# A change to a kernel

A Trainium2 kernel in raw Bass. Each change is traced through the code before it is run; then its result is given, and at the end why.

## The inputs

From the reference program:

~~~python
D_MODEL = 1024
BATCH = 1
SEQ = 1024
DEPTH = 2
MEM_LEN = 256
A_HEADS = 8
A_HEAD_DIM = 64
IDX_HEADS = 4
IDX_DIM = 64
TOPK_MAX = 256
B_HEADS = 4
B_QK_DIM = 64
B_V_DIM = 2 * B_QK_DIM
MIX_WIDTH = A_HEADS * A_HEAD_DIM + B_HEADS * B_V_DIM
MEM_HEADS = 4
MEM_HEAD_DIM = D_MODEL // MEM_HEADS
D_FF = 2816
CONV_WIDTH = 3
ROPE_THETA = 500000.0
ROPE_FRACTION = 4
Q_BLOCK = 128
EPS = 1e-6
SPLITS = (A_HEADS * A_HEAD_DIM, A_HEAD_DIM, A_HEAD_DIM,
          IDX_HEADS * IDX_DIM, IDX_DIM, IDX_HEADS,
          2 * B_HEADS * B_QK_DIM, 2 * B_HEADS * B_QK_DIM, B_HEADS * B_V_DIM)
IN_WIDTH = sum(SPLITS)
kernel_name = 'hybrid_dsa_diffattn_convglu_trunk'
_drawn_inputs = setup_inputs
def setup_inputs(seed: int = 0) -> dict:
    key = jax.random.key(seed)
    ks = jax.random.split(key, 24)
    f32 = jnp.float32
    def nrm(k, shape, scale):
        return jax.random.normal(k, shape, f32) * scale
    def gain(k, shape):
        return 1.0 + 0.02 * jax.random.normal(k, shape, f32)
    offset = jax.random.randint(ks[2], (BATCH, 1), 0, 1024, dtype=jnp.int32)
    positions = offset + jnp.arange(SEQ, dtype=jnp.int32)[None, :]
    return {
        'x': nrm(ks[0], (BATCH, SEQ, D_MODEL), 1.0),
        'mem': nrm(ks[1], (BATCH, MEM_LEN, D_MODEL), 1.0),
        'positions': positions,
        'mix_norm_g': gain(ks[3], (DEPTH, D_MODEL)),
        'w_in': nrm(ks[4], (DEPTH, D_MODEL, IN_WIDTH), D_MODEL ** -0.5),
        'lambda_q1': nrm(ks[5], (DEPTH, B_QK_DIM), 0.1),
        'lambda_k1': nrm(ks[6], (DEPTH, B_QK_DIM), 0.1),
        'lambda_q2': nrm(ks[7], (DEPTH, B_QK_DIM), 0.1),
        'lambda_k2': nrm(ks[8], (DEPTH, B_QK_DIM), 0.1),
        'diff_norm_g': gain(ks[9], (DEPTH, B_V_DIM)),
        'w_out': nrm(ks[10], (DEPTH, MIX_WIDTH, D_MODEL), MIX_WIDTH ** -0.5),
        'mem_attn_norm_g': gain(ks[11], (DEPTH, D_MODEL)),
        'mem_norm_g': gain(ks[12], (DEPTH, D_MODEL)),
        'w_q_mem': nrm(ks[13], (DEPTH, D_MODEL, D_MODEL), D_MODEL ** -0.5),
        'w_kv_mem': nrm(ks[14], (DEPTH, D_MODEL, 2 * D_MODEL), D_MODEL ** -0.5),
        'w_o_mem': nrm(ks[15], (DEPTH, D_MODEL, D_MODEL), D_MODEL ** -0.5),
        'ffn_norm_g': gain(ks[16], (DEPTH, D_MODEL)),
        'w_gate_up': nrm(ks[17], (DEPTH, D_MODEL, 2 * D_FF), D_MODEL ** -0.5),
        'conv_w': nrm(ks[18], (DEPTH, CONV_WIDTH, D_FF), CONV_WIDTH ** -0.5),
        'conv_b': nrm(ks[19], (DEPTH, D_FF), 0.02),
        'w_down': nrm(ks[20], (DEPTH, D_FF, D_MODEL), D_FF ** -0.5),
        'final_norm_g': gain(ks[21], (D_MODEL,)),
    }
def setup_inputs(seed=0):
    import zlib
    import numpy as np
    out = dict(_drawn_inputs(seed))
    spreads = {}
    factors = {'diff_norm_g': 3.555,
     'mem_attn_norm_g': 8.0,
     'mem_norm_g': 8.0,
     'ffn_norm_g': 3.036,
     'conv_b': 4.238,
     'final_norm_g': 2.742}
    for name, (base, spread) in spreads.items():
        noise = np.random.default_rng([zlib.crc32(name.encode()), seed]).standard_normal(out[name].shape)
        drawn = base * np.exp(spread * noise) if base else spread * noise
        out[name] = __import__('jax').numpy.asarray(drawn.astype(out[name].dtype))
    for name, factor in factors.items():
        out[name] = (out[name] * factor).astype(out[name].dtype)
    return out
~~~

## The kernel

This version passes the check below. Parts that the changes do not touch are left out, as marked.

~~~python
from contextlib import ExitStack
import math
import numpy as np
import concourse.bass as bass
from concourse import mybir
DEPTH, T, D, MEM, F = 2, 1024, 1024, 256, 2816
P = 128
KC = D // P
NB = T // P
HALF = 512
A_HEADS, DH, I_HEADS, B_HEADS = 8, 64, 4, 4
TOPK = 256
# ... lines 13 to 22 left out
R_RA1, R_RA2, R_IQ = 0, W_RA, 2 * W_RA
R_VA = R_IQ + W_IQ
R_KB = R_VA + W_VA
R_RB1 = R_KB + 8 * REST
R_RB2 = R_RB1 + W_RB
R_QB = R_RB2 + W_RB
R_QA = R_QB + 8 * REST
C_VB = R_QA + 8 * REST
IN_W = C_VB + B_HEADS * P
G_MIX, G_MQ, G_MK, G_FF, G_DIFF = 0, 8, 16, 24, 32
G_CB, G_CW, G_LAM = 33, 33 + NF, 33 + 4 * NF
G_W = G_LAM + 4 * DH
def weight_units():
    u = [("ra", i, KC, W_RA) for i in range(2)] + [("iq", 0, KC, P), ("iq", 1, KC, W_IQ - P), ("va", 0, KC, W_VA)]
    u += [("kb", i, KC, P) for i in range(3)] + [("rb", i, KC, W_RB) for i in range(2)] + [("qb", i, KC, P) for i in range(3)]
    u += [("vb", (p, h), KC // 2, 2 * P) for p in range(2) for h in range(2)]
    u += [("qa", i, KC, P) for i in range(3)]
    u += [("out", m, KC, P) for m in range(KC)]
    u += [("qm", m, KC, P) for m in range(KC)]
    u += [("om", m, KC, P) for m in range(KC)]
    u += [("gate", 0, KC, P), ("up", 0, KC, P)]
    for g, n in enumerate(FG):
        u += [("down", (g, m), n, P) for m in range(KC)]
    return u
UNITS = weight_units()
U = len(UNITS)
U_AT = {(k, i): n for n, (k, i, _, _) in enumerate(UNITS)}
F0 = [2 * DN]
OM, DOWN = U_AT["om", 0], U_AT["down", (0, 0)]
PRODUCTS = [("B22", "a"), ("B11", "b"), ("X3", "a"), ("X4", "b"), ("X1", "c"), ("X6", "a"), ("X7", "b")]
NPR = len(PRODUCTS)
NQ = NPR * (NF - 1)
ND = NPR * DN
NW = NQ + ND
DN_SUMS = 2 * DN
DN_PRODUCTS = [("B22",), ("B11",), ("B12", "B22", -1), ("B21", "B11", -1), ("B11", "B12", 0), ("B21", "B22", 0), ("B11", "B22", 1)]
DN_ADDS = [[(0, 0, -1), (1, 1, 1)], [(0, 0, 1), (1, 1, -1)], [(0, 1, 1)], [(1, 0, 1)], [(1, 1, -1)], [(0, 0, -1)], [(0, 0, 1), (1, 1, -1)]]
DN_FIRST = (0, 1, NPR - 1)
SUMS = [0, 1, 4, 5, 6]
BLOCKS_AT = {m: [("X6", m)] for m in range(4)}
BLOCKS_AT.update({m: [("X4", m - 4), ("X3", m - 4)] for m in range(4, 7)})
BLOCKS_THEN = [[("X4", 3), ("X3", 3)], [("X1", k) for k in range(4)], [("X7", k) for k in range(4)]]
BLOCKS = sum((BLOCKS_AT[m] for m in range(7)), []) + sum(BLOCKS_THEN, [])
NBL = len(BLOCKS)
N_EARLY = sum(len(BLOCKS_AT[m]) for m in range(7))
def blocks_until(b):
    i = BLOCKS.index(b)
    return i + 1 + KC * (i >= N_EARLY)
RAW_FIRST = [b for b in BLOCKS if b[0] in ("X1", "X3", "X4")]
SUM_FIRST = [b for b in BLOCKS if b[0][0] == "X"]
CHUNK_AT = [4, 5, 0, 1, 2, 3]
CHUNK_STEP = {4 * DN: [0, 1], 5 * DN + 6: [2, 3], 6 * DN + 4: [4, 5]}
def parts(n):
    kind, _, kc, _ = UNITS[n]
    return [range(0, kc // 2), range(kc // 2, kc)] if kind == "out" else [range(kc)]
def splits(n, part=-1):
    return sum(len(parts(i % U)) for i in range(n)) + range(len(parts(n % U)))[part] + 1
N_PROJ = U_AT["qa", 2] + 1
FIRST_ROW = {"ra": R_RA1, "iq": R_IQ, "va": R_VA, "kb": R_KB, "rb": R_RB1, "qb": R_QB, "qa": R_QA}
TILES = [n for n in range(N_PROJ) if UNITS[n][0] != "vb"]
TILE_ROW = {}
for _n in TILES:
    TILE_ROW[_n] = FIRST_ROW[UNITS[_n][0]] + sum(UNITS[_m][3] for _m in TILES if _m < _n and UNITS[_m][0] == UNITS[_n][0])
FROM_PSUM = ("qb", "qa")
def section(n):
    return U_AT[UNITS[n][0], 1] + 1 if UNITS[n][0] in ("ra", "rb") else n + 1
def section_tiles(n):
    return TILES.index(n) + 1
TILES_OF = {m: [r for r, n in enumerate(TILES) if section(n) == m] for m in range(N_PROJ + 1)}
VW_AFTER = U_AT["kb", 0]
MEM_AFTER = U_AT["iq", 1]
I_BLOCKS = {U_AT["kb", 0]: [7, 6], U_AT["kb", 1]: [5, 4], U_AT["kb", 2]: [3, 2]}
I_LAST = U_AT["kb", 2]
ROUNDS = {n: 2 for n in range(I_LAST + 2, N_PROJ)}
ROUNDS[section(U_AT["rb", 0])] = 1
for _n in (U_AT["rb", 1], U_AT["vb", (0, 0)], U_AT["vb", (0, 1)], U_AT["vb", (1, 1)]):
    ROUNDS[_n] = 3
STEPS = [(h, NB - 1 - i if h % 2 else i) for h in range(B_HEADS) for i in range(NB)]
STEP_AT = {step: u for u, step in enumerate(STEPS)}
POOL_SPLITS = range(U_AT["qb", 0], N_PROJ + 1)
# ... lines 103 to 110 stand in the diff
def b_events():
    ev = []
    steps = STEPS
    for u in range(len(steps) + 3):
        if u < len(steps):
            ev += [("S", *steps[u], 0), ("S", *steps[u], 1)]
        ev += [("KV", j) for j in KV_B.get(u, [])]
        if u >= 3:
            ev.append(("V", *steps[u - 3]))
        if 2 <= u < len(steps) + 2:
            ev.append(("T", *steps[u - 2]))
    return ev
def a_units():
    return [(qb, g) for qb in reversed(range(NB)) for g in range(2)]
def layer_jobs(l):
    j = []
    for n in range(N_PROJ):
        kind, i, _, _ = UNITS[n]
        if kind != "vb":
            j.append(("unit", n))
        elif i[1] == 0:
            j += [("VB", i[0], 0), ("VB", i[0], 1)]
        j += [("ssq", 0), ("ssqc", 0)] * (n == 0) + [("TVW",)] * (n == VW_AFTER)
        j += [("TM0", 0), ("TM0", 1)] * (l == 0 and n == MEM_AFTER)
        j += [("I", qb, h) for qb in I_BLOCKS.get(n, []) for h in range(I_HEADS)]
    j += b_events()[:-B_LATE] + a_events()
    j += [("unit", U_AT["out", m]) for m in range(KC)]
    for kind, i in MEMORY:
        if kind == "qm":
            j.append(("unit", U_AT["qm", i]))
        else:
            j += [("ssqc", 1)] if kind == "ssqc" else [(kind, i, 0), (kind, i, 1)]
    j += [("unit", U_AT["om", m]) for m in range(KC)]
    j += [("unit", U_AT["gate", 0]), ("ssq", 2), ("unit", U_AT["up", 0])]
    for f in range(1, NF):
        j += [("GU", f), ("GUc", f)]
    j += [("D", p, i) for p in range(NPR) for i in range(2)]
    j += [("unit", n) for n in range(DOWN, len(UNITS))]
    return j
OUT_ORDER = [5, 6, 7, 4, 0, 1, 2, 3]
MEMORY = [("qm", 0), ("ssqc", 1), ("qm", 1), ("qm", 2), ("SM", 0), ("qm", 3), ("qm", 4), ("SM", 1), ("qm", 5), ("qm", 6), ("qm", 7)]
MEMORY += [("TM", 0), ("SM", 2), ("VM", 0), ("TM", 1), ("SM", 3), ("VM", 1), ("TM", 2), ("TM", 3), ("VM", 2), ("VM", 3)]
def a_events():
    un = a_units()
    ev = []
    for v in range(len(un) + 2):
        done = v // 2 - 1 if v % 2 and v >= 3 else None
        scores = [("SA", *un[v], i) for i in range(4)] if v < len(un) else []
        turned = a_transposes(*un[v - 1]) if 1 <= v <= len(un) else []
        ev += [("KV", j) for j in KV_A.get(v, [])]
        if v == 0:
            late = b_events()[-B_LATE:]
            ev += scores[:1] + late[:2] + scores[1:3] + late[2:]
        else:
            ev += scores[:3]
        if v == 2:
            ev += [("TB", h) for h in range(2, B_HEADS)]
        if done is not None:
            ev.append(("VA", un[2 * done][0]))
        ev += turned[:1] + scores[3:] + turned[1:]
        if v == 1:
            ev += [("TB", h) for h in range(2)]
    return ev
def a_transposes(qb, g):
    return [("TA", qb, g, k) for k in range(0, qb + 1, 2)]
JOBS = [(0, "X", tb) for tb in range(NB)] + [(l, *job) for l in range(DEPTH) for job in layer_jobs(l)]
JOBS += [(DEPTH - 1, "Y", 0), (DEPTH - 1, "ssqc", 3)] + [(DEPTH - 1, "Y", tb) for tb in range(1, NB)]
J = {name: n for n, name in enumerate(JOBS)}
assert len(J) == len(JOBS)
SETS = 4
N_POOL = 3
FIRST_SEL = (B_HEADS - 1) * NB + 4
assert FIRST_SEL > B_STEPS[-1] + 1
BY_VEC, BY_ACT = SEL[:3], SEL[3:]
TAB_STEPS = 12
REFUSED = 16384.0
NORMS = 3
def program(nc, x, mem, pos, cols, gfin, w_in, w_out, w_q, w_kv, w_o, w_gu, w_dn, ident_in, vecs_in, cmask_in, h_spill, qk_spill, v_spill, cs_spill, act_spill, xm_spill, kv_spill, rows_sum, cols_sum, out):
    f32, f32r, i32, i16, u16, u8, i8 = (mybir.dt.float32, mybir.dt.float32r, mybir.dt.int32, mybir.dt.int16, mybir.dt.uint16, mybir.dt.uint8, mybir.dt.int8)
    ALU, ACT, AX = mybir.AluOpType, mybir.ActivationFunctionType, mybir.AxisListType
    ctx = ExitStack()
    with ctx:
# ... lines 193 to 409 left out
        def wait_full(eng, job, l=None):
            eng.wait_ge(full[J[name(job, l)] % SETS], J[name(job, l)] // SETS + 1)
# ... lines 412 to 534 left out
                wait_full(eng, ("VA", qb + 1))
            dst, src = pt_a[:, 1 - g, k:k + nk, :].rearrange("p k q -> p (k q)"), bank(job)[:, 0:nk * HALF]
            ins = nc.vector.tensor_copy(dst, src) if by_vector(job) else nc.scalar.activation(dst, src, mybir.ActivationFunctionType.Copy)
            ins.then_inc(drained_of(job), 1)
        block = ctx.enter_context(nc.Block())
        @block.sync
        def _(sp):
            def spill(r):
                n, slot = TILES[r], r % 2
                rows, r0 = rows_of(r), TILE_ROW[n]
                after(sp, qhi_done, r + 1)
                sp.dma_start(qk_spill[0, r0:r0 + rows.stop, :], t_hi[slot][rows, :].bitcast(f32)).then_inc(hi_out[slot], 16)
                after(sp, qlo_done, r + 1)
                sp.dma_start(qk_spill[1, r0:r0 + rows.stop, :], t_lo[slot][rows, :].bitcast(f32)).then_inc(lo_out[slot], 16)
            def wait_spilled(n_tiles):
                for slot in range(2):
                    after(sp, hi_out[slot], 16 * ((n_tiles - slot + 1) // 2))
                    after(sp, lo_out[slot], 16 * ((n_tiles - slot + 1) // 2))
            def load(dst, p0, part, first_rows, heads, done, t):
                for row, n, d in zip(first_rows, (HALF_ROT, HALF_ROT, REST), (0, HALF_ROT, 2 * HALF_ROT)):
                    sp.dma_start(dst[p0 + d:p0 + d + n, :, t].bitcast(f32),
                                 qk_spill[part, row:row + n * heads, t].rearrange("(c r) t -> r c t", r=n)).then_inc(done, 16)
            def load_queries(dst, first_rows, heads, done, t=slice(0, T)):
                for part in range(2):
                    load(dst, DH * part, part, first_rows, heads, done, t)
            def load_keys(dst, first_rows, heads, done):
                for part in range(2):
                    for half in range(2):
                        load(dst[part], DH * half, part, first_rows, heads, done, slice(0, T))
            def load_index():
                after(sp, spill_dma, 16 * KC)
                after(sp, xlo_done, KC)
                sp.wait_ge(rstd_ready, 2 * now["layer"] + 1)
                wait_spilled(4)
                rows, late = (R_RA1 + HALF_ROT, R_RA2 + HALF_ROT, R_IQ + REST), min(I_BLOCKS[VW_AFTER]) * P
                load_keys([k_idx[:, part:part + 1, :] for part in range(2)], (R_RA1, R_RA2, R_IQ), 1, idx_dma)
                load_queries(q_idx[:, :, :], rows, I_HEADS, idx_dma, slice(late, T))
                load_queries(q_idx[:, :, :], rows, I_HEADS, idx_rest, slice(SEL[0] * P, late))
            def load_head(h):
                load_head_keys(h)
                load_head_queries(h)
            def load_head_queries(h):
                k = h % 2
                load_queries(q_b[k][:, :, :], (R_RB1 + 16 * h, R_RB2 + 16 * h, R_QB + 2 * REST * h), 2, stack_dma[k])
            def load_head_keys(h):
                k = h % 2
                load_keys([k_b[k][:, part, :, :] for part in range(2)], (R_RA1 + 48 + 16 * h, R_RA2 + 48 + 16 * h, R_KB + 2 * REST * h), 2,
                          stack_dma[k])
            def load_values(h):
                sp.dma_start(v_pair[:, h % 2, :], v_spill[h, :, :]).then_inc(v_dma[h % 2], 16)
            def load_sparse(h0, h1, done):
                load_queries(q_a[:, h0:h1, :], (R_RB1 + 64 + 8 * h0, R_RB2 + 64 + 8 * h0, R_QA + REST * h0), h1 - h0, done)
            def load_memory_weights(f):
                c0 = P * f
                sp.dma_start(fr[f % 2][:, :].rearrange("p (k c) -> p k c", c=P),
                             w_kv[now["layer"], :, c0:c0 + P].rearrange("(k p) c -> p k c", p=P)).then_inc(fr_dma[f % 2], 16)
            def memory_done(f):
                wait_drained(sp, ("KV", 2 * f))
                wait_drained(sp, ("KV", 2 * f + 1))
                sp.dma_start(kv_spill[f, :, :], kv_st[:, f % 2, :]).then_inc(kv_out[f % 2], 16)
                if f + 2 < 2 * KC:
                    load_memory_weights(f + 2)
            def load_later_head(h):
                wait_full(sp, ("S", *STEPS[(h - 1) * NB - 1], 1))
                load_head(h)
                wait_full(sp, ("V", *STEPS[(h - 1) * NB - 1]))
                load_values(h)
            def first_memory_loads():
                wait_lows(sp, now["layer"] * U + N_PROJ - 1)
                for f in range(2):
                    load_memory_weights(f)
                wait_full(sp, ("unit", N_PROJ - 1))
                sp.wait_ge(xm_out, 16 * DEPTH)
                for b in range(2):
                    sp.dma_start(xm[b][:, :], xm_spill[now["layer"], b, :, :]).then_inc(xm_dma, 16)
            def attention_loads():
                wait_spilled(NR)
                load_head(1)
                for f in range(0, 2):
                    memory_done(f)
                load_later_head(2)
# ... lines 616 to 622 stand in the diff
                after(sp, thr_done, 1)
# ... lines 624 to 630 stand in the diff
                wait_sum(sp, NPR * f - 1)
            def load_pair(f):
                for tile, c0 in zip(gu_raw[f % 2], (P * f, F + P * f)):
                    sp.dma_start(tile[:, :].rearrange("p (k c) -> p k c", c=P),
                                 w_gu[now["layer"], :, c0:c0 + P].rearrange("(k p) c -> p k c", p=P)).then_inc(gu_dma[f % 2], 16)
            def store_act(f):
                after(sp, ga_done, f + 1)
                sp.dma_start(act_spill[f, :, :], cv[:, f % 2, :]).then_inc(act_out[f % 2], 16)
            def load_act(c):
                sp.dma_start(chunk_at(2, c), act_spill[F0[0] + c, :, :]).then_inc(act_in[c], 16)
            def load_quad(b):
                first, a = DN * (b[1] == "2"), HALF * (b[2] == "2")
                for k in range(2):
                    f = first + 4 * k
                    sp.dma_start(quad_blocks(b, k), act_spill[f:f + 4, :, a:a + HALF].rearrange("f p t -> p f t")).then_inc(quad_dma[b][k], 16)
            def load_down_weights(n):
                l, (p, j) = now["layer"], divmod(n, DN)
                r0, r1 = slice(P * j, P * j + P), slice(P * (DN + j), P * (DN + j) + P)
                left, right = slice(0, HALF), slice(HALF, D)
                src = (rows_sum[l, r0, left], rows_sum[l, r0, right], w_dn[l, r0, left], w_dn[l, r1, right],
                       cols_sum[l, r0, :], cols_sum[l, r1, :], w_dn[l, r0, left])[p]
                sp.dma_start(down_weights(n), src).then_inc(dw_dma[n % 4], 16)
                if p == NPR - 1:
                    after(sp, ddiff_done, max(j - 3, 0))
                    sp.dma_start(down_second(n), w_dn[l, r1, right]).then_inc(d2_dma[n % 4], 16)
            def copy_weights(m):
                l, r, c = now["layer"], slice(P * m, P * m + P), slice(2 * P * m, 2 * P * m + 2 * P)
                sp.dma_start(rows_sum[l, r, :], w_dn[l, r, :]).then_inc(pre_copy, 16)
                sp.dma_start(cols_sum[l, c, :], w_dn[l, c, 0:HALF]).then_inc(pre_copy, 16)
            def down_loads():
                after(sp, pre_sum, 16 * 2 * KC)
                for n in range(4):
                    load_down_weights(n)
                for k in range(2):
                    after(sp, act_out[k], 16 * DN)
                wait_product(sp, NQ - 6)
                load_quad("B22")
                store_act(NF - 2)
                for n in range(4, ND):
                    after(sp, plo_done, NQ + n - 3)
                    load_down_weights(n)
                    if n == 5:
                        wait_product(sp, NQ - 3)
                        load_quad("B11")
                    if n == 9:
                        store_act(NF - 1)
                    if n == 11:
                        load_quad("B12")
                    if n == 17:
                        load_quad("B21")
                    if n == 3 * DN:
                        for k in range(2):
                            after(sp, act_out[k], 8 * NF)
                        for c in range(2):
                            load_act(c)
                    if n == 5 * DN + 2:
                        after(sp, dsum_done, 5 * DN - DN_SUMS)
                        for c in range(2, 4):
                            load_act(c)
                    if n == 6 * DN + 1:
                        after(sp, dsum_done, 6 * DN - DN_SUMS)
                        for c in range(4, 6):
                            load_act(c)
            def load_pairs():
                wait_lows(sp, now["layer"] * U + DOWN - 1)
                load_pair(1)
                for f in range(1, NF - 1):
                    pair_used(f)
                    if f + 2 < NF:
                        load_pair(f + 2)
                    store_act(f - 1)
            for tb in range(NB):
                sp.dma_start(tok_in[:, tb, :], x[0, tb * P:(tb + 1) * P, :]).then_inc(x_dma[tb], 16)
            for g in range(DEPTH * U):
                l, n = divmod(g, U)
                kind, i, kc, c = UNITS[n]
                now["layer"] = l
                s = g % 2
                if kind == "down":
                    grp, col = i
# ... lines 711 to 731 left out
                if n == N_PROJ + 2:
                    wait_drained(sp, ("S", *STEPS[-1], 1))
# ... lines 734 to 853 left out
        def _(act):
# ... lines 855 to 907 left out
            def evacuate_t(h, qb):
# ... lines 909 to 911 left out
                if u > 3:
                    wait_full(act, ("V", *STEPS[u - 4]))
                A(pt_b[:, 0:qb + 1, c * P:(c + 1) * P], bank(job)[:, 0:(qb + 1) * P].rearrange("p (k q) -> p k q", q=P),
                  ACT.Copy).then_inc(drained_of(job), 1)
            def evacuate_v(h, qb):
# ... lines 917 to 919 left out
                if u > 3:
                    wait_drained(act, ("V", *STEPS[u - 4]))
# ... lines 922 to 966 left out
            for l in range(DEPTH):
# ... lines 968 to 1043 left out
                for ev in b_events()[:-B_LATE]:
                    if ev[0] == "S" and ev[3] == 1:
                        h, qb = ev[1], ev[2]
                        u, n = STEP_AT[h, qb], (qb + 1) * P
                        for c in range(2):
                            wait_drained(act, ("S", h, qb, c))
                            A(exps(2 * u + c)[:, 0:n], exps(2 * u + c)[:, 0:n], ACT.Exp, scale=-1.0, bias=nbb[:, u % 2, c:c + 1],
                              accum_out=smb[:, u % 2, c:c + 1]).then_inc(exb_done, 1)
                    elif ev[0] == "S" and STEP_AT[ev[1], ev[2]] - 1 in B_STEPS:
# ... lines 1053 to 1057 left out
                def root_heads():
                    for step in STEPS[-4:]:
# ... lines 1060 to 1277 left out
        def _(dve):
# ... lines 1279 to 1384 left out
            for l in range(DEPTH):
# ... lines 1386 to 1566 left out
                for u in range(B_HEADS * NB + 1):
                    if u == 1:
                        after(dve, v_out, 16)
                    if u < B_HEADS * NB:
                        for j in KV_B.get(u - 1, []):
                            keep_memory(j)
                    if u < B_HEADS * NB:
                        h, qb = STEPS[u]
                        n = (qb + 1) * P
                        for c in range(2):
                            job = ("S", h, qb, c)
# ... lines 1578 to 1583 left out
                    if u:
                        w = (STEPS[u - 1][1] + 1) * P
# ... lines 1586 to 1599 left out
                    if u == B_HEADS * NB:
                        for j in KV_B.get(u - 1, []):
# ... lines 1602 to 1622 left out
                for ev in a_events():
                    v = units.index((ev[1], ev[2])) if ev[0] in ("SA", "TA") else None
                    if ev[0] == "SA":
# ... lines 1626 to 1641 left out
                        if qb - 1 in SEL and first <= 4 * g + i < first + 5:
                            if (v, i) == (0, first):
                                wait_full(dve, ("T", *STEPS[-1]))
# ... lines 1645 to 1915 left out
        def _(pe):
# ... lines 1917 to 2004 left out
            for l in range(DEPTH):
# ... lines 2006 to 2057 left out
                for ev in b_events()[:-B_LATE]:
# ... lines 2059 to 2062 left out
                    if ev[0] == "S":
# ... lines 2064 to 2261 left out
~~~

## The check

Each version is built for the chip and then run in the instruction-level simulator with its race detector on. The run must end, and the outputs must be finite and agree with the reference within bounds. A version can fail by a data race, a semaphore race, a deadlock, NaN or inf, wrong values, a read of memory that it has not written, or a refusal by the build. The simulator fills memory that was never written with NaN and refuses most reads of bytes that still belong to an earlier tile.

## Change 1, to the kernel above

~~~diff
--- before.py
+++ after.py
@@ -103,8 +103,8 @@
 B_STEPS = [u for u, (_, qb) in enumerate(STEPS) if qb < NB // 2][:32 - sum(ROUNDS.values())]
 B_LATE = 3
 KV_JOBS = 4 * KC
-KV_B = {2: [0, 1], 3: [2, 3], 12: [4], 13: [5], 14: [6], 15: [7], 16: [8], 17: [9], 18: [10], 19: [11], 28: [12], 29: [13], 30: [14], 31: [15]}
-KV_A = {1: [16, 17, 18], 2: [19, 20, 21], 8: [22, 23], 10: [24, 25], 12: [26, 27], 16: [28, 29, 30, 31]}
+KV_B = {2: [0, 1], 3: [2, 3], 10: [4], 11: [5], 12: [6], 13: [7], 14: [8], 15: [9], 16: [10], 17: [11], 18: [12], 19: [13], 28: [14], 29: [15], 30: [16], 31: [17]}
+KV_A = {1: [18, 19, 20], 2: [21, 22, 23], 8: [24, 25], 10: [26, 27], 12: [28, 29], 16: [30, 31]}
 assert sorted(sum(KV_B.values(), []) + sum(KV_A.values(), [])) == list(range(KV_JOBS))
 KV_SLOT = (N_PROJ + 1) % 2
 assert U % 2 == 0
@@ -616,7 +616,7 @@
                 for f in range(2, 4):
                     memory_done(f)
                 load_later_head(3)
-                for f in range(4, 6):
+                for f in range(4, 7):
                     memory_done(f)
                 load_sparse(0, 4, qa_dma)
                 load_sparse(4, 7, qa_dma)
@@ -624,7 +624,7 @@
                 load_keys([k_a[:, part:part + 1, :] for part in range(2)], (R_RA1 + 40, R_RA2 + 40, R_VA + W_KA), 1, qa_dma)
                 after(sp, ab_ready, B_HEADS * NB - 2)
                 load_sparse(7, 8, qa_last)
-                for f in range(6, 2 * KC):
+                for f in range(7, 2 * KC):
                     memory_done(f)
             def pair_used(f):
                 after(sp, plo_done, NPR * (f - 1) + 5)
~~~

### Trace

1. Hunks in order.
 - `KV_B`: the memory jobs of iterations 12..19 (4..11) become jobs 4..13 in iterations 10..19, and 28..31 now carry 14..17. It touches PE job order, `fr`, `kv_st` and the drains.
 - `KV_A`: starts at 18 and ends with `[30, 31]`.
 - `range(4, 6)` becomes `range(4, 7)`: `memory_done(6)` moves ahead of the sparse loads on the sync queue.
 - `range(6, 2 * KC)` becomes `range(7, 2 * KC)`.

2. Counts. `KV_JOBS` is 4*8 = 32. `KV_B` lists 0..3, 4..13 and 14..17, so 18 jobs. `KV_A` lists 18..20, 21..23, 24,25, 26,27, 28,29, 30,31, so 14. The printed assert holds. `memory_done` runs for f = 0,1, then 2,3, then 4,5,6, then 7..15: each once. This closes.

3. Which load feeds which job? `memory_done(f)` waits on the drains of `("KV", 2 * f)` and `("KV", 2 * f + 1)`, so jobs 2f and 2f+1 belong to weight column f. `first_memory_loads` issues f = 0 and 1; afterwards `memory_done(f)` issues `load_memory_weights(f + 2)` into `fr[f % 2]`. Hence jobs 4,5 need `memory_done(0)`, jobs 8,9 need `memory_done(2)`, jobs 10,11 need `memory_done(3)`, and jobs 12,13 need `memory_done(4)`.

4. First trips. The sync queue runs `memory_done(0)` and `memory_done(1)` after jobs 0..3 (iterations 2,3), so f = 2,3 are loaded. `load_later_head(2)` then waits for S of step 7 and for `("V", *STEPS[7])`. In `b_events`, V of step u-3 is emitted in iteration u, so V of step 7 is in iteration 10. Does job 4, now in iteration 10 before that V, depend on something behind this wait? Job 4 is f = 2, loaded by `memory_done(0)`, which stands ahead of `load_later_head(2)`. No cycle.

5. Middle trips. After V of step 7, `memory_done(2)` waits for jobs 4,5 (iterations 10,11) and loads f = 4 for job 8 in iteration 14. `memory_done(3)` waits for jobs 6,7 (iterations 12,13) and loads f = 5 for job 10 in iteration 16. Each load waits only on earlier PE jobs, so this stretch progresses.

6. Next on the sync queue is `load_later_head(3)`. It waits for S of step (3-1)*8-1 = 15, emitted in iteration 15, loads the head, then executes `wait_full(sp, ("V", *STEPS[(h - 1) * NB - 1]))`, that is V of step 15. That V is in iteration 15+3 = 18. `memory_done(4)`, which loads f = 6, comes only after it.

7. What does iteration 18 issue? The order in `b_events` is two S jobs, then `ev += [("KV", j) for j in KV_B.get(u, [])]`, then `("V", *steps[u - 3])`. With the new table, `18: [12]` puts job 12 immediately before V of step 15. Job 12 needs f = 6. The old table had job 10 there (f = 5), which `memory_done(3)` had already loaded.

8. Can the wait be met otherwise? `wait_full` asks for `J[name(job, l)] // SETS + 1` on the semaphore of that residue, so it counts that job itself among the jobs of its residue; the PE loop `for ev in b_events()[:-B_LATE]` takes events in list order. The Trainium skill, in its TensorE page, says matmuls start and complete in program order, only weight loads being pulled ahead. V of step 15 cannot pass job 12. Could f = 6 come from another load? The initial loads cover 0 and 1, and every later column comes from `memory_done` alone, so `memory_done(4)` is the only issuer.

9. The cycle is: job 12 waits for f = 6; f = 6 waits on the sync queue for V of step 15; V of step 15 waits behind job 12. The lines by which job 12 waits for the data of `fr` are left out. `fr_dma` is incremented by each load, and a correct consumer of column 6 has to wait for its increment.

10. The second hunk. `memory_done(6)` waits for jobs 12,13, now in iterations 18 and 19, and loads f = 8 for job 16 in iteration 30. It stands before `thr_done` and `ab_ready` at 30, so job 16 would not depend on that later wait. Job 18 (A unit 1) needs f = 9 from `memory_done(7)` after jobs 14,15, in iterations 28,29. This move closes no cycle by itself, but it lies behind the stuck queue.

11. Weighing. The assert and the tail of the schedule hold. The cycle in iteration 18 does not depend on timing, and already stands in layer 0. A missing data wait would give a race instead, but the per-load `fr_dma` count points to a wait. The forecast is a deadlock between the sync queue and PE at `("KV", 12)`.

Verdict before the run: it deadlocks (chance of passing: 3 in 100).

### Result

The version deadlocked.

~~~text
DeadlockException: Deadlock detected!
simulate(): machine quiescent with 49 timeline(s) still parked — deadlock:
  core 0 I-16475: parked on SemWait { wait: SyncWait { sync_type: semaphore, id: 226, ant_name: Some("fr_dma0"), wait_mode: sem_ge_imm, wait_value: Some(64), wait_reg: None }, receive_overhead_ns: 29 }
  core 0 I-1731: parked on SemWait { wait: SyncWait { sync_type: semaphore, id: 147, ant_name: Some("rca_ready"), wait_mode: sem_ge_imm, wait_value: Some(1), wait_reg: None }, receive_overhead_ns: 35 }
[cut]
~~~

## Trying a fix

Step 9 found this fault: `fr_dma0` at 64 is the fourth layer-0 load into `fr[0]`, column f = 6, which `18: [12]` needs too early. `rca_ready` is likely downstream; the message is cut. Moving `memory_done(4)` before `load_later_head(3)` supplies column 6 and keeps the new table.

~~~diff
--- before.py
+++ after.py
@@ -614,8 +614,8 @@
                     memory_done(f)
                 load_later_head(2)
-                for f in range(2, 4):
+                for f in range(2, 5):
                     memory_done(f)
                 load_later_head(3)
-                for f in range(4, 7):
+                for f in range(5, 7):
                     memory_done(f)
                 load_sparse(0, 4, qa_dma)
~~~

`memory_done(4)` now waits only for the drains of jobs 8 and 9, issued in iterations 14 and 15, so column 6 no longer depends on V of step 15. Head 3 is first used at step 24, after that wait can be met. Each column is still handled once, in order. The remaining risk is the left-out code: its position for column 7, or a buffer tied to the old job table, could hide a second fault. Chance of passing: 77 in 100.

The patched version passed the check.

The run confirms that the fault is gone and that no second one shows in the simulator; the patched version was not run on a chip. It cures the fault and keeps both tables and the early `memory_done(6)`. It changes one order besides: `load_head(3)` now stands behind the drains of jobs 8 and 9. The link of `rca_ready` to the stall was a guess at left-out lines.

## Why change 1 failed

The rule that decides the case is that an in-order queue may not put the only load a job needs behind a wait for work that the matmul queue issues after that job. It comes from the code's in-order queues and waits. Before the change job 12 stood in iteration 28, long after V of step 15 in iteration 18, so the order on the sync queue did no harm. A chip would hang too, not run: the debugging page of the Trainium skill lists an unsatisfiable set of waits as a cause of hangs.

The trace in hindsight. The forecast was right. Step 7 decided it, by finding job 12 just ahead of V of step 15 in iteration 18, and step 9 closed the cycle. Step 9 rested on left-out lines for the consumer's wait on `fr`; the parked wait on `fr_dma0` settles that there is one. It also settles step 11's layer 0: in layer 1 the same column would need 16 * (8 + 4) = 192. The message does not name the other instructions of the cycle, so their ids stay open. Step 10 found no cycle in the second move, and the patched version passed with `memory_done(6)` still ahead of the sparse loads.

To carry over. When jobs are moved earlier in one engine's order, find the load each moved job needs and check that every wait ahead of that load on its issuing queue can be met by work ahead of the job.
